# A change to a kernel

A Trainium2 kernel in Tile for eight cores. Each change is traced through the code before it is run; then its result is given, and at the end why.

## The inputs

From the reference program:

~~~python
D_MODEL = 1024
BATCH = 1
SEQ = 256
DEPTH = 2
GRID_W = 64
CTX_LEN = 256
MIX_WIDTH = D_MODEL
M_HEADS = 4
M_DV = MIX_WIDTH // (2 * M_HEADS)
M_DK = M_DV // 2
M_CHUNK = 128
A_HEADS = 8
A_KV_HEADS = 2
A_GROUP = A_HEADS // A_KV_HEADS
A_DH = (MIX_WIDTH - M_HEADS * M_DV) // A_HEADS
Q_BLOCK = 128
ROPE_THETA = 10000.0
D_FF = ((8 * D_MODEL // 3 + 127) // 128) * 128
N_EXPERTS = 8
TOP_K = 2
D_FF_EXPERT = 7 * D_MODEL // 2
EPS = 1e-6
SPLIT_SIZES = (M_HEADS * M_DK, M_HEADS * M_DK, M_HEADS * M_DV, M_HEADS * M_DV, 4 * M_HEADS,
               A_HEADS * A_DH, A_KV_HEADS * A_DH, A_KV_HEADS * A_DH)
D_IN = sum(SPLIT_SIZES)
kernel_name = 'hybrid_mlstm_gqa_moe_dit_prefix'
_drawn_inputs = setup_float32
def setup_float32(seed: int = 0) -> dict:
    key = jax.random.key(0)
    ks = jax.random.split(key, 26)
    D = D_MODEL
    n_dense = (DEPTH + 1) // 2
    n_moe = DEPTH // 2
    def nrm(k, shape, scale):
        return jax.random.normal(k, shape, jnp.float32) * scale
    f_bias = jnp.linspace(3.0, 6.0, M_HEADS, dtype=jnp.float32)
    mlstm_gate_b = jnp.concatenate([
        nrm(ks[8], (DEPTH, M_HEADS), 0.1),
        f_bias + nrm(ks[9], (DEPTH, M_HEADS), 0.1),
        nrm(ks[10], (DEPTH, M_HEADS), 0.1),
        f_bias + nrm(ks[11], (DEPTH, M_HEADS), 0.1)], axis=-1)
    return {
        'x': nrm(ks[0], (BATCH, SEQ, D), 1.0),
        'c': nrm(ks[1], (BATCH, D), 1.0),
        'ctx': nrm(ks[2], (BATCH, CTX_LEN, D), 1.0),
        'c_ctx': nrm(ks[3], (D,), 1.0),
        'ada_w': nrm(ks[4], (DEPTH, D, 6 * D), 0.5 * D ** -0.5),
        'ada_b': nrm(ks[5], (DEPTH, 6 * D), 0.02),
        'norm1_w': 1.0 + nrm(ks[6], (DEPTH, D), 0.02),
        'norm2_w': 1.0 + nrm(ks[7], (DEPTH, D), 0.02),
        'w_in': nrm(ks[12], (DEPTH, D, D_IN), D ** -0.5),
        'mlstm_gate_b': mlstm_gate_b,
        'mlstm_norm_w': 1.0 + nrm(ks[13], (DEPTH, M_HEADS * M_DV), 0.02),
        'q_norm_w': 1.0 + nrm(ks[14], (DEPTH, A_DH), 0.02),
        'k_norm_w': 1.0 + nrm(ks[15], (DEPTH, A_DH), 0.02),
        'w_out': nrm(ks[16], (DEPTH, MIX_WIDTH, D), MIX_WIDTH ** -0.5),
        'ffn_w_gate': nrm(ks[17], (n_dense, D, D_FF), D ** -0.5),
        'ffn_w_up': nrm(ks[18], (n_dense, D, D_FF), D ** -0.5),
        'ffn_w_down': nrm(ks[19], (n_dense, D_FF, D), D_FF ** -0.5),
        'moe_router': nrm(ks[20], (n_moe, D, N_EXPERTS), D ** -0.5),
        'moe_w_gate': nrm(ks[21], (n_moe, N_EXPERTS, D, D_FF_EXPERT), D ** -0.5),
        'moe_w_up': nrm(ks[22], (n_moe, N_EXPERTS, D, D_FF_EXPERT), D ** -0.5),
        'moe_w_down': nrm(ks[23], (n_moe, N_EXPERTS, D_FF_EXPERT, D), D_FF_EXPERT ** -0.5),
        'final_norm_w': 1.0 + nrm(ks[24], (D,), 0.02),
    }
def setup_float32(seed=0):
    import zlib
    import numpy as np
    out = dict(_drawn_inputs(seed))
    spreads = {}
    factors = {'norm1_w': 3.885,
     'norm2_w': 4.067,
     'mlstm_norm_w': 6.29,
     'q_norm_w': 8.0,
     'k_norm_w': 8.0,
     'final_norm_w': 2.856}
    for name, (base, spread) in spreads.items():
        noise = np.random.default_rng([zlib.crc32(name.encode()), seed]).standard_normal(out[name].shape)
        drawn = base * np.exp(spread * noise) if base else spread * noise
        out[name] = jnp.asarray(drawn.astype(out[name].dtype))
    for name, factor in factors.items():
        out[name] = (out[name] * factor).astype(out[name].dtype)
    return out
def setup_inputs():
    return {k: jnp.asarray(v).astype(jnp.bfloat16) for k, v in setup_float32(0).items()}
~~~

## The kernel

This version passes the check below. Parts that the changes do not touch are left out, as marked.

~~~python
from contextlib import ExitStack
import ml_dtypes
import numpy as np
from concourse import mybir
import concourse.bass as bass
BF = mybir.dt.bfloat16
F32 = mybir.dt.float32
F16 = mybir.dt.float16
ALU = mybir.AluOpType
ACT = mybir.ActivationFunctionType
AX = mybir.AxisListType
C = ("core_a", "core_b", "hbm")
GROUPS = [list(range(8))]
# ... lines 14 to 27 left out
def _consts():
# ... lines 29 to 41 left out
    t = np.arange(256)
    row = (t // 64).astype(np.float32)
    col = (t % 64).astype(np.float32)
    inv = (10000.0 ** (-np.arange(16, dtype=np.float32) / 16)).astype(np.float32)
    ang = np.concatenate([row[:, None] * inv, col[:, None] * inv], 1)
    cos, sin = np.cos(ang).astype(np.float32), np.sin(ang).astype(np.float32)
    pc = np.zeros((8, 128, 144), np.float32)
    pair = (np.arange(128) % 64) // 2
    for r in range(8):
        tt = slice(32 * r, 32 * r + 32)
        pc[r, :, 0:32] = cos[tt][:, pair].T
        pc[r, :, 32:64] = 1.0
        pc[r, :, 64:96] = sin[tt][:, pair].T
        h, d = r // 2, r % 2
        pc[r, 64 + d * 8 + h, 140] = 1.0
        pc[r, 64 + d * 8 + 4 + h, 141] = 1.0
        pc[r, 96 + d * 8 + 4 + h, 142] = 1.0
        pc[r, :, 130 + r] = 1.0
        for g in range(16):
            isf = (g // 4) % 2
            pc[r, g, 138] = 1.0 - isf
            pc[r, g, 139] = isf
    c["pc"] = pc
    al = np.zeros((2, 512, 512), bool)
    i = np.arange(256)
    for d in range(2):
        tri = (i[:, None] <= i[None, :]) if d == 0 else (i[:, None] >= i[None, :])
        al[d, :256, :256] = tri
        al[d, 256:, 256:] = tri
        al[d, 256:, :256] = True
    A = al.astype(np.float32)
    st = A.reshape(2, 4, 128, 512).transpose(0, 2, 1, 3).reshape(2, 128, 2048)
# ... lines 74 to 80 stand in the diff
    V, S, G, T = nc.vector, nc.scalar, nc.gpsimd, nc.tensor
    cst = _consts()
    dr = {k: nc.inline_tensor(np.ascontiguousarray(v), name="cst_" + k) for k, v in cst.items()}
    pid = nc.sync.partition_id()
    es = ExitStack()
    with es:
        P1 = es.enter_context(tc.tile_pool(name="persist", bufs=1))
        PS = es.enter_context(tc.tile_pool(name="ps", bufs=7, space=bass.MemoryType.PSUM))
        SL = es.enter_context(tc.tile_pool(name="slots", bufs=8))
        es.enter_context(tc.manual_schedule())
        es2 = ExitStack()
        AP_ = es2.enter_context(tc.tile_pool(name="acts", bufs=1))
        def bank(name):
            return PS.tile([128, 512], F32, name=name, tag="bank")
        def slot(name):
            return SL.tile([128, 6144], BF, name=name, tag="slot")
        def gate(t):
            G.memset(t[0:1, 0:1], 0.0)
        def exchange(parts, after=None, before=None):
            with tc.collective(replica_groups=GROUPS, shared_outs=[p[0] for p in parts], sems=len(parts)) as cc:
                if before is not None:
                    before()
                for j, (d, s_, kw) in enumerate(parts):
                    cc.remote_dma_broadcast_einops(d, s_, remote_sem=cc.sems[j], **kw)
                if after is not None:
                    after()
                for j, (d, s_, kw) in enumerate(parts):
                    cc.wait_inc(cc.sems[j], 16, acquire=[d])
        vc = AP_.tile([16, 128], BF, name="vc")
        vrows = AP_.tile([112, 128], BF, name="vrows")
        vrows2 = AP_.tile([96, 128], BF, name="vrows2")
        xin = AP_.tile([64, 1024], BF, name="xin", tag="hm")
# ... lines 113 to 116 left out
        def rows(t, at, n, ap):
            G.dma_start(out=t[at:at + n, :], in_=ap)
# ... lines 119 to 128 left out
        def load_win(i, ts, which, c0=0, c1=768, k0=0, k1=8):
            w = kp(ins["w_in"][i])
            b = (1552, 0, 768)[which]
            load(kview(ts[which], 768)[:, k0:k1, c0:c1], w[:, k0:k1, b + c0:b + c1])
# ... lines 133 to 146 left out
        S.preload_act_table_set("silu_and_others")
# ... lines 148 to 169 left out
        iotaf = f32c[:, 512:768]
        identb, onesb, ltrib = bfc[:, 0:128], bfc[:, 128:256], bfc[:, 768:896]
        ropeC, ropeS, gsel, eoh = pcs[:, 0:64], pcs[:, 64:128], pcs[64:128, 140:143], pcs[:, 130:138]
# ... lines 173 to 176 left out
        def zero(ps, n=512):
            T.matmul(ps[:, 0:n], lhsT=zr[:, 512:640], rhs=zr[:, 0:n], start=True, stop=True, skip_group_check=True)
        wbank = PS.tile([128, 512], F32, name="wbank", tag="wbank", bufs=1)
        def warm(n):
            for _ in range(n):
                T.matmul(wbank[:], lhsT=wz[:, 0:128], rhs=wz[:], start=True, stop=True)
        vec = P1.tile([128, 96], F32, name="vec")
        vecb = P1.tile([128, 112], F32, name="vecb")
        warm(WARM[0])
        pa0 = bank("pa0")
        zero(pa0, 16)
# ... lines 188 to 198 left out
        def ada_mm3(i, w, n):
# ... lines 200 to 205 left out
            V.tensor_reduce(mine[:], pa[:, 0:6 * n].rearrange("p (m t v) -> p m v t", m=n, t=3), AX.X, ALU.add)
            every = P1.tile([128, 8, n, 2], F32, name=f"every{i}{n}")
            return every[:].rearrange("p r m v -> p (r m) v"), (every[:], mine[:], dict(repeat="R p m v -> S p R m v"))
        def ada_mm(i, pa, w, n):
# ... lines 210 to 217 left out
            return every[:].rearrange("p r m v -> p (r m) v"), (every[:], mine[:], dict(repeat="R p m v -> S p R m v"))
        modt = {}
        def ada_bias(i, md, v0, n):
            V.tensor_tensor(md, md, vecb[:, 48 * i + 8 * v0:48 * i + 8 * v0 + 8 * n].unsqueeze(2).to_broadcast([128, 8 * n, 2]), ALU.add)
            for v in range(n):
                modt[i, v0 + v] = md[:, 8 * v:8 * v + 8, :]
        Acol = {}
        def ada_scale(i, j):
            A1 = P1.tile([128, 8, 2], F32, name=f"A1{i}{j}")
            wv = vecb[:, 96 + 8 * i:104 + 8 * i] if j == 0 else vec[:, 16 + 8 * i:24 + 8 * i]
            V.tensor_scalar_add(A1[:], modt[i, (1, 4)[j]], 1.0)
            V.tensor_tensor(A1[:], A1[:], wv.unsqueeze(2).to_broadcast([128, 8, 2]), ALU.mult)
# ... lines 230 to 233 left out
        warm(WARM[10])
        xt = PS.tile([128, 8, 64], BF, name="xt", tag="bank")
        ss = AP_.tile([64, 1], F32, name="ss")
        S.preload_act_table_set("natural_log_exp_and_others")
        S.activation(AP_.tile([64, 1024], BF, name="sqx", tag="scr")[:], xin[:], ACT.Square, accum_out=ss[:])
# ... lines 239 to 242 left out
        xT = P1.tile([128, 8, 64], F32, name="xT")
        h0 = AP_.tile([128, 8, 64], F32, name="h0", tag="h")
        def before_mods0():
# ... lines 246 to 248 left out
            for at, nm_ in ((60, "q_norm_w"), (62, "k_norm_w")):
                G.dma_start(out=vrows2[at:at + 2, :].rearrange("l (h f) -> l h f", h=2),
                            in_=ins[nm_][:, :].unsqueeze(1).to_broadcast([2, 2, 64]))
            G.dma_start(out=vrows2[80:82, 0:16], in_=ins["mlstm_gate_b"][:, :])
# ... lines 253 to 264 left out
        warm(WARM[1])
        prb = bank("prb")
        T.matmul(prb[:, 0:64], lhsT=ss[:].to_broadcast([64, 128]), rhs=identf[0:64, 0:64], start=True, stop=True)
        warm(WARM[12])
        V.tensor_copy(xT[:], xt[:])
        for k0 in (0, 4):
            ks = slice(k0, k0 + 4)
            V.tensor_tensor(h0[:, ks], xT[:, ks], vecb[:, 96 + k0:100 + k0].unsqueeze(2).to_broadcast([128, 4, 64]), ALU.mult)
            V.tensor_tensor(h0[:, ks], h0[:, ks], prb[:, 0:64].unsqueeze(1).to_broadcast([128, 4, 64]), ALU.mult)
        ada_bias(0, md0, 0, 2)
        G.tensor_copy(f32c[:, 128:768], bfc[:, 128:768])
# ... lines 276 to 278 left out
        def ln(v):
            return v.rearrange("p k (l n) -> p k l n", n=32)
        class Norm:
# ... lines 282 to 291 left out
            def feed(self, k0, k1):
                n = self.n
                S.activation(self.sq[:, k0:k1, 0:n], xT[:, k0:k1, 0:n], ACT.Square)
                for k in range(k0, k1):
                    T.matmul(self.pss[:, 0:n], lhsT=onesf, rhs=self.sq[:, k, 0:n], start=(self.seen == 0), stop=(self.seen == 7))
                    self.seen += 1
                if self.A is not None:
                    self.scale(k0, k1)
            def scale(self, k0, k1):
                n = self.n
                (V if self.sv else G).tensor_tensor(ln(self.h[:, k0:k1, 0:n]), ln(xT[:, k0:k1, 0:n]),
                                self.A[:, k0:k1, 0:n // 32].unsqueeze(3).to_broadcast([128, k1 - k0, n // 32, 32]), ALU.mult)
# ... lines 304 to 310 left out
            def split(self, sh, hl):
# ... lines 312 to 315 left out
                for k0 in range(0, 8, 2):
                    hv = self.h[:, k0:k0 + 2, 0:n]
                    V.tensor_tensor(hv, hv, r[:, 0:n].unsqueeze(1).to_broadcast([128, 2, n]), ALU.mult)
                    V.tensor_tensor(ln(hv), ln(hv), sh[:, k0:k0 + 2, 0:n // 32].unsqueeze(3).to_broadcast([128, 2, n // 32, 32]), ALU.add)
                    S.activation(hl[:, k0:k0 + 2, 0, 0:n], hv, ACT.Copy)
# ... lines 321 to 323 left out
        class Norm0:
            def split(self, sh, hl):
                sc = modt[0, 1]
                def lo(k0):
                    V.tensor_tensor(hl[:, k0:k0 + 2, 1, :].bitcast(F16), h0[:, k0:k0 + 2, :], hl[:, k0:k0 + 2, 0, :], ALU.subtract)
                for k0 in range(0, 8, 2):
                    hv = h0[:, k0:k0 + 2, :]
                    V.scalar_tensor_tensor(ln(hv), sc[:, k0:k0 + 2, :].unsqueeze(3).to_broadcast([128, 2, 2, 32]), 1.0, ln(hv),
                                           ALU.add, ALU.mult)
                    V.tensor_tensor(ln(hv), ln(hv), sh[:, k0:k0 + 2, :].unsqueeze(3).to_broadcast([128, 2, 2, 32]), ALU.add)
                    S.activation(hl[:, k0:k0 + 2, 0, :], hv, ACT.Copy)
# ... lines 335 to 338 left out
        G.memset(kz[:], 0.0)
        def mixer(i, need_ctx, nrm, win, wo, win_after, post):
            hl = AP_.tile([128, 8, 2, 64], BF, name="hl", tag="hl")
            nrm.split(modt[i, 0], hl)
            Wc, Wa, Wb = (kview(t, 768) for t in win)
            def wcol(c0, w):
                if c0 >= 1552:
                    return Wc[:, :, c0 - 1552:c0 - 1552 + w]
                if c0 >= 1536:
                    return wgt[:, :, 0:w]
                return Wa[:, :, c0:c0 + w] if c0 < 768 else Wb[:, :, c0 - 768:c0 - 768 + w]
            def proj(ps, sl, c0, w):
                W_ = wcol(c0, w)
                for k in range(8):
                    for t in range(2):
                        T.matmul(ps[0:w, sl * 64:sl * 64 + 64], lhsT=W_[:, k], rhs=term(t, hl[:, k, t, :]),
                                 start=(k == 0 and t == 0), stop=(k == 7 and t == 1))
            send = AP_.tile([128, 8, 4, 64], F32, name="send", tag="big2")
            G.memset(send[64:128, :, 3, :], 0.0)
            pB = bank("pB")
            zero(pB)
            cols = [(1552 + s * 128, 128) for s in range(6)] + [(1536, 16)]
            for k in range(8):
                for sl, (c0, w) in enumerate(cols):
                    for t in range(2):
                        T.matmul(pB[0:w, sl * 64:sl * 64 + 64], lhsT=wcol(c0, w)[:, k], rhs=term(t, hl[:, k, t, :]),
                                 start=False, stop=(k == 7 and t == 1), skip_group_check=True)
            if i == 0:
                for j in range(3):
                    V.tensor_copy(s3[:, :, j, :], silv)
                    if j < 2:
                        V.tensor_tensor(silv, silv, s3[:, :, j, :], ALU.subtract)
                vt = PS.tile([128, 96], BF, name="vt", tag="bank")
# ... lines 372 to 402 stand in the diff
            V.tensor_scalar(gm[:], gm[:], pcs[0:16, 139:140], None, ALU.mult)
# ... lines 404 to 413 stand in the diff
                V.tensor_tensor(ov, qk[sl_, 0:4, :], qr[sl_, 0:4, :], ALU.mult)
                V.tensor_tensor(send[64:128, 4 * p:4 * p + 4, 1, :], qk[sl_, 4:5, :].to_broadcast([64, 4, 64]),
                                qr[sl_, 4:5, :].to_broadcast([64, 4, 64]), ALU.mult)
# ... lines 417 to 426 stand in the diff
                G.tensor_copy(send[96:112, :, 3, :], gh[:].unsqueeze(1).to_broadcast([16, 8, 64]))
            exchange([(rec[:], send[:].rearrange("p s b (l n) -> p s b l n", l=2),
                       dict(rearrange="R p S b l n -> S p b l R n"))],
                     after=win_after, before=send_gates)
            sg = AP_.tile([128, 4, 64], F32, name="sg")
            def outgate():
                pC = bank("pC")
                for s in range(4):
                    proj(pC, s, 1024 + s * 128, 128)
                return pC
            def outgate2(pC):
                V.tensor_scalar(sg[:], pC[:, 0:256].rearrange("p (s n) -> p s n", s=4), -80.0, -1.0, ALU.max, ALU.mult)
                S.activation(sg[:], sg[:], ACT.Exp)
                S.activation(sg[:], sg[:], ACT.Ln, bias=1.0)
                S.activation(sg[:], sg[:], ACT.Exp, scale=-1.0)
                V.tensor_tensor(sg[:], vec[:, 40 + 4 * i:44 + 4 * i].unsqueeze(2).to_broadcast([128, 4, 64]), sg[:], ALU.mult)
            if i == 1:
                pC = outgate()
            warm(WARM[2 + 4 * i])
            if i == 1:
                outgate2(pC)
            rv = rec[:].rearrange("p b l r n -> p b l (r n)")
            nt = 4 if need_ctx else 2
            tbs = range(nt)
            def sbs_of(tb):
                return (0, 1, 2, 3) if tb < 2 else (2, 3)
            def tok(p0, p1, blk, tb):
                return rv[p0:p1, blk, tb // 2, 128 * (tb % 2):128 * (tb % 2) + 128]
            kzv = kz[:].rearrange("p j (l n) -> p j l n", l=2)
            V.tensor_copy(kzv[64:128, 1], rv[64:128, 1])
            S.activation(kzv[0:64, 0], rv[0:64, 1], ACT.Copy)
# ... lines 458 to 473 left out
            def att_max(tb):
                V.tensor_reduce(nm[:, tb:tb + 1], pSs[tb][:, (0 if tb < 2 else 256):512], AX.X, ALU.max, negate=True)
# ... lines 476 to 483 left out
            V.tensor_reduce(Bc[:], pbv, AX.X, ALU.add)
# ... lines 485 to 488 left out
            for tb in range(4):
                T.matmul(pu[:, tb * 128:(tb + 1) * 128], lhsT=uc[:, tb:tb + 1].to_broadcast([128, 128]), rhs=identf,
                         start=True, stop=True)
            att_max(0)
            if need_ctx:
# ... lines 494 to 497 left out
            for tb in tbs:
                a, b = (0, 512) if tb < 2 else (256, 512)
                V.tensor_tensor_reduce(scr[:, a:b], pu[:, a:b], M_ts[:, tb, a:b], 1.0, 0.0, ALU.add, ALU.max,
                                       Mc[:, tb:tb + 1])
            Mn = AP_.tile([128, 4], BF, name="Mn")
            V.tensor_scalar(Mn[:, 0:nt], Mc[:, 0:nt], -1.0, None, ALU.mult)
# ... lines 504 to 507 left out
            G.memset(vm[:, :, 128:129], 1.0)
            G.memset(va[:, :, 64:128], 1.0)
# ... lines 510 to 512 left out
            S.activation(vm[:, :, 0:128], pvm[:].rearrange("p (t n) -> p t n", t=4), ACT.Copy)
# ... lines 514 to 516 left out
            S.activation(va[:, :, 0:64], pva[:, 0:256].rearrange("p (t n) -> p t n", t=4), ACT.Copy)
            Pa = AP_.tile([128, 4, 512], F32, name="Pa", tag="Pa")
            def att_exp(sb):
                n = 256 if (sb < 2 or not need_ctx) else 512
                pS = bank("pS")
                T.matmul(pS[:, 0:n], lhsT=kz[:, 1, sb * 128:(sb + 1) * 128], rhs=rv[:, 0, 0:n // 256], start=True, stop=True)
                for tb in range(n // 128):
                    T.matmul(pS[:, tb * 128:(tb + 1) * 128], lhsT=nm[:, tb:tb + 1].to_broadcast([128, 128]), rhs=identb,
# ... lines 525 to 527 left out
            def lstm_exp(sb):
                n = 256 if (sb < 2 or not need_ctx) else 512
# ... lines 530 to 533 left out
                for tb in range(n // 128):
                    T.matmul(pm[:, tb * 128:(tb + 1) * 128], lhsT=Mn[:, tb:tb + 1].to_broadcast([128, 128]), rhs=identb,
                             start=False, stop=True, skip_group_check=True)
                S.activation(Pm[:, sb, 0:n], pm[:, 0:n], ACT.Exp, bias=uc[:, sb:sb + 1])
                V.tensor_tensor(Pm[:, sb, 0:n], Pm[:, sb, 0:n], psm[:, 0:n], ALU.mult)
# ... lines 539 to 546 left out
            G.memset(s2[:, :, 1, :], 0.0)
            hm = AP_.tile([128, 4, 128], F32, name="hm", tag="hm")
            dn = AP_.tile([128, 4], F32, name="dn")
            def lstm_out(half):
# ... lines 551 to 559 left out
                V.scalar_tensor_tensor(d2, pov[:, :, 128], -1.0, d2, ALU.mult, ALU.max)
                V.reciprocal(d2, d2)
                V.tensor_tensor(hm[:, 2 * half:2 * half + 2, :], pov[:, :, 0:128],
                                d2.unsqueeze(2).to_broadcast([128, 2, 128]), ALU.mult)
            rla = AP_.tile([64, 512], F32, name="rla", tag="scr")
            pO = bank("pO")
            def att_out():
                for sb in (2, 3, 0, 1):
                    n = 256 if (sb < 2 or not need_ctx) else 512
# ... lines 569 to 571 left out
            if need_ctx:
# ... lines 573 to 575 left out
            for l in range(nt // 2):
                V.tensor_tensor(s2[0:64, :, 1, 32 * l:32 * l + 32], pO[0:64, 256 * l:256 * l + 256].rearrange("p (r n) -> p r n", r=8),
                                rla[:, 256 * l:256 * l + 256].rearrange("p (r n) -> p r n", r=8), ALU.mult)
# ... lines 579 to 581 left out
            for l in range(nt // 2):
                S.activation(s2[:, :, 0, 32 * l:32 * l + 32],
                             pt[:, 256 * l:256 * l + 256].rearrange("p (r n) -> p r n", r=8), ACT.Copy)
            if i == 0:
                mdB, partB = ada_mm3(0, adaB, 4)
            if not need_ctx:
                G.memset(s2[:, :, 0, 32:64], 0.0)
            r2 = AP_.tile([128, 8, 2, 64], F32, name="r2", tag="r2")
            if i == 0:
                pC = outgate()
                outgate2(pC)
                mod1.append(ada_mm3(1, kview(ada1, 768), 6))
            warm(WARM[3 + 4 * i])
            exchange([(r2[:], s2[:], dict(rearrange="R p S b n -> S p R b n"))] + ([partB] if i == 0 else []), after=post.after)
            n = 64 if need_ctx else 32
# ... lines 597 to 599 left out
            V.tensor_tensor(ym[:, :, 0:n], r2v[:, :, 0, 0, 0:n], r2v[:, :, 1, 0, 0:n], ALU.add)
# ... lines 601 to 605 left out
            warm(WARM[13])
            for p in range(2):
                av = r2v[0:64, :, p, 1, 0:n]
                sl_ = slice(64 * p, 64 * p + 64)
                V.tensor_copy(yl[sl_, 4:8, 0, 0:n], av)
                if p == 0:
                    V.tensor_tensor(yl[sl_, 4:8, 1, 0:n].bitcast(F16), av, yl[sl_, 4:8, 0, 0:n], ALU.subtract)
                else:
                    ya = AP_.tile([64, 4, 64], BF, name="ya")
                    V.tensor_copy(ya[:, :, 0:n], av)
                    V.tensor_tensor(yl[sl_, 4:8, 1, 0:n].bitcast(F16), av, ya[:, :, 0:n], ALU.subtract)
            V.tensor_tensor(ym[:, :, 0:n], ym[:, :, 0:n], sg[:, :, 0:n], ALU.mult)
            rstd(sqm[:, :, 0:n], pzv, 128)
            V.tensor_tensor(ym[:, :, 0:n], ym[:, :, 0:n], sqm[:, :, 0:n], ALU.mult)
            V.tensor_copy(yl[:, 0:4, 0, 0:n], ym[:, :, 0:n])
            V.tensor_tensor(yl[:, 0:4, 1, 0:n].bitcast(F16), ym[:, :, 0:n], yl[:, 0:4, 0, 0:n], ALU.subtract)
            if i == 0:
                ada_bias(0, mdB, 2, 4)
                ada_scale(0, 1)
            pw = [bank("pw0"), bank("pw1")]
            for t in pw:
                zero(t, 256)
            WOv = kview(wo, 768)
            for ks in ((4, 8), (0, 4)):
                for m in range(8):
                    Wm = WOv[:, :, m * 128:(m + 1) * 128] if m < 6 else wor[:, :, (m - 6) * 128:(m - 5) * 128]
                    for k in range(*ks):
                        for t in range(2):
                            T.matmul(pw[m // 4][:, (m % 4) * 64:(m % 4) * 64 + n], lhsT=Wm[:, k], rhs=term(t, yl[:, k, t, 0:n]),
                                     start=False, stop=(k == 3 and t == 1), skip_group_check=True)
            pwv = [t[:, 0:256].rearrange("p (m n) -> p m n", m=4) for t in pw]
            tmp = AP_.tile([128, 8, 64], F32, name="tmp")
            for m0, m1 in ((0, 4), (4, 6), (6, 8)):
                ms = slice(m0, m1)
# ... lines 640 to 646 stand in the diff
        wo0, go_wo0 = load_wo(0)
        wgu = slot("wgu")
        wdn = slot("wdn")
        ffx = slot("ffx")
        ada1 = slot("ada1")
        WG, WU = (wgu[:, 2816 * j:2816 * j + 2816].rearrange("p (k f) -> p k f", k=8) for j in range(2))
        WD = wdn[:, 0:3072].rearrange("p (m f) -> p m f", m=3)
        ft = ((0, 128), (128, 256), (256, 352))
        def after_e1():
            gate(win0[2][:, 256:768])
            load_win(0, win0, 2, 256, 768)
            load_ada(0, adaB, 2048, 512)
            go_wo0()
            load(WG, kp(ins["ffn_w_gate"][0]))
            load(WU, kp(ins["ffn_w_up"][0]))
            for m, (a, b) in enumerate(ft):
                load(WD[0:b - a, m, :], ins["ffn_w_down"][0, a:b, :])
            load_ada(1, kview(ada1, 768), 0, 768)
            load(rt[:], ins["moe_router"][0].rearrange("(k p) e -> p k e", p=128))
        n2 = {}
        mod1 = []
        def feed2(a, b):
            if a == 0:
                n2[0] = Norm(AP_, 64, Acol[0, 1])
            n2[0].feed(a, b)
        mixer(0, True, Norm0(), win0, wo0, after_e1, Post(None, feed2))
        win1 = slots_win(1)
        wo1, go_wo1 = load_wo(1)
        hl = AP_.tile([128, 8, 2, 64], BF, name="hl", tag="hl")
        n2[0].split(modt[0, 3], hl)
        S.preload_act_table_set("silu_and_others")
        warm(WARM[4])
# ... lines 679 to 682 left out
            for j in range(3):
                load_win(1, win1, j)
            load_wgt(1)
            go_wo1()
        md1, part1 = mod1[0]
        exchange([(HA[j], hl[:, 2 * j:2 * j + 2], dict(repeat="R p k t n -> S p R k t n")) for j in range(4)] + [part1],
                 after=after_h)
        aT = AP_.tile([128, 3, 2, 512], BF, name="aT", tag="Pa")
        for m, (a, b) in enumerate(ft):
            w = b - a
            pgt = bank("pgt")
            pup = bank("pup")
            for kh in range(4):
                for (ps, W_) in ((pgt, WG), (pup, WU)):
                    for k in range(2):
                        for t in range(2):
                            T.matmul(ps[0:w, :], lhsT=W_[:, 2 * kh + k, a:b], rhs=term(t, HA[kh][:, :, k, t, :]),
                                     start=(kh == 0 and k == 0 and t == 0), stop=(kh == 3 and k == 1 and t == 1),
                                     skip_group_check=True)
            fe = AP_.tile([128, 512], F32, name="fe", tag="fe", bufs=2)
            S.activation(fe[0:w, :], pgt[0:w, :], ACT.Silu)
            V.tensor_tensor(fe[0:w, :], fe[0:w, :], pup[0:w, :], ALU.mult)
            S.activation(aT[0:w, m, 0, :], fe[0:w, :], ACT.Copy)
            V.tensor_tensor(aT[0:w, m, 1, :].bitcast(F16), fe[0:w, :], aT[0:w, m, 0, :], ALU.subtract)
            if m == 1:
                ada_bias(1, md1, 0, 6)
                ada_scale(1, 0)
                ada_scale(1, 1)
        S.preload_act_table_set("natural_log_exp_and_others")
        f4 = lambda ap: ap.rearrange("p (s m n) -> p s m n", s=8, m=2)
        ffv = ffx[:].bitcast(F32)
# ... lines 714 to 720 stand in the diff
                pds[m] = bank("pd")
            for kk in kks:
                a, b = ft[kk]
                for t in range(2):
                    T.matmul(pds[m][:], lhsT=WD[0:b - a, kk, m * 128:(m + 1) * 128], rhs=term(t, aT[0:b - a, kk, t, :]),
                             start=(kk == 0 and t == 0), stop=(kk == 2 and t == 1), skip_group_check=True)
        for m in range(3):
            down(m, (0, 1))
        nrm1 = Norm(AP_, 64, Acol[1, 0])
        moe_slots = [slot(f"moe{j}") for j in range(4)]
        def load_moe(j, t):
            f0 = 256 * j
            load(t[:, 0:2048].rearrange("p (k f) -> p k f", k=8), kp(ins["moe_w_gate"][0, 0])[:, :, f0:f0 + 256])
            load(t[:, 2048:4096].rearrange("p (k f) -> p k f", k=8), kp(ins["moe_w_up"][0, 0])[:, :, f0:f0 + 256])
            load(t[:, 4096:6144].rearrange("p (j f) -> p j f", j=2),
                 ins["moe_w_down"][0, 0, f0:f0 + 256, :].rearrange("(j p) f -> p j f", p=128))
        def after_p3():
            gate(moe_slots[0])
# ... lines 739 to 772 stand in the diff
            for j in range(4, 6):
                t = slot(f"moe{j}")
                moe_slots.append(t)
                load_moe(j, t)
        n2b = {}
        def after_e2b():
            for j in range(6, 8):
                t = slot(f"moe{j}")
                moe_slots.append(t)
                if j == 6:
                    gate(t)
                load_moe(j, t)
        MP = {}
        def feed4(a, b):
            if a == 0:
                n2b[0] = Norm(P1, 32, Acol[1, 1])
            n2b[0].feed(a, b)
        mixer(1, False, nrm1, win1, wo1, after_e1b, Post(after_e2b, feed4))
        es2.close()
        SB = es.enter_context(tc.tile_pool(name="slotsb", bufs=5))
# ... lines 793 to 799 stand in the diff
                T.matmul(plg[0:32, 0:8], lhsT=term(t, hl[:, k, t, 0:32]), rhs=rt[:, k, :], start=(k == 0 and t == 0), stop=(k == 7 and t == 1))
        ptk = PS.tile([128, 1024], BF, name="ptk", tag="bank")
# ... lines 802 to 809 stand in the diff
        V.max(top[:], lg[:])
# ... lines 811 to 816 stand in the diff
        wf = MA.tile([32, 8], F32, name="wf")
        w2 = MA.tile([32, 8], F32, name="w2")
        V.tensor_scalar(w2[:], lg[:], top[:, 1:2], gt[:, 1:2], ALU.is_equal, ALU.mult)
        V.tensor_scalar(wf[:], lg[:], top[:, 0:1], gt[:, 0:1], ALU.is_equal, ALU.mult)
        V.tensor_tensor(wf[:], wf[:], w2[:], ALU.add)
        S.preload_act_table_set("silu_and_others")
        hall = MA.tile([128, 2, 1024], BF, name="hall", tag="t4a")
        wall = MA.tile([128, 2, 8], F32, name="wall")
        def after_pay():
            for j in range(8, NG):
                t = SB.tile([128, 6144], BF, name=f"moeb{j}", tag="slotb") if j < 13 else slot(f"moe{j}")
                moe_slots.append(t)
                if j == 8:
                    gate(t)
                load_moe(j, t)
        exchange([(hall[:], pay[:], dict(repeat="R (a b) f -> S (R b) a f", sizes={"a": 2})),
                  (wall[:], wf[:], dict(repeat="R (a b) f -> S (R b) a f", sizes={"a": 2}))], after=after_pay)
# ... lines 834 to 842 stand in the diff
        V.tensor_reduce(wsf[:], wx[:], AX.X, ALU.add)
        mk = MA.tile([128, 2], BF, name="mk")
        V.tensor_scalar(mk[:], wsf[:], 0.0, None, ALU.is_gt)
        T.matmul(pp[:, 0:1], lhsT=ltrib, rhs=mk[:, 0:1], start=True, stop=True)
        T.matmul(pp[:, 1:2], lhsT=onesb, rhs=mk[:, 0:1], start=True, stop=False)
        T.matmul(pp[:, 1:2], lhsT=ltrib, rhs=mk[:, 1:2], start=False, stop=True)
        T.matmul(pp[:, 2:3], lhsT=onesb, rhs=mk[:, 0:1], start=True, stop=False)
        T.matmul(pp[:, 2:3], lhsT=onesb, rhs=mk[:, 1:2], start=False, stop=True)
        cnt = MA.tile([128, 1], mybir.dt.int32, name="cnt")
        V.tensor_scalar(cnt[:], pp[:, 2:3], 1.0, None, ALU.max)
        pos = MA.tile([128, 2], F32, name="pos")
# ... lines 854 to 860 stand in the diff
        ne = nc.tensor.value_load(cnt[0:1, 0:1], min_val=1, max_val=256)
        sr = T.shape_register(0)
        T.move_shape([sr], [[(1, ne)]])
        def mm(o, lhsT, rhs, start, stop):
# ... lines 865 to 872 stand in the diff
            ov = Xe[:, 2 * q:2 * q + 2, :].rearrange("p k n -> p (k n)")
            if q % 2:
                V.tensor_copy(ov, px[:])
            else:
                S.activation(ov, px[:], ACT.Copy)
        pgu = pgu + [wbank]
        SelT = MA.tile([128, 2, 2, 128], BF, name="SelT")
        gsl = MA.tile([128, 2], F32, name="gsl")
        NTT = 2 * NG
        aes = {}
        def gateup(f):
            t = moe_slots[f // 2]
            j = f % 2
            ps = pgu[f % 3]
            for u in range(2):
                W_ = t[:, 2048 * u:2048 * u + 2048].rearrange("p (k f) -> p k f", k=8)
                for k in range(8):
                    mm(ps[:, 256 * u:256 * u + 256], W_[:, k, j * 128:(j + 1) * 128], Xe[:, k, :], k == 0, k == 7)
            fe = MA.tile([128, 256], F32, name="fem", tag="fem", bufs=3)
            S.activation(fe[:], ps[:, 0:256], ACT.Silu)
            ae = MA.tile([128, 256], BF, name="ae", tag="ae", bufs=4)
            V.tensor_tensor(ae[:], fe[:], ps[:, 256:512], ALU.mult)
            aes[f] = ae
        def downp(f):
            W_ = moe_slots[f // 2][:, 4096:6144].rearrange("p (j f) -> p j f", j=2)[:, f % 2]
            for m in range(8):
                mm(py[m // 2][:, (m % 2) * 256:(m % 2) * 256 + 256], W_[:, m * 128:(m + 1) * 128], aes[f][:], False, f == NTT - 1)
        for f in range(NTT):
            gateup(f)
            if f >= 2:
                downp(f - 2)
            if f == NTT - 1:
                pst = PS.tile([128, 1024], BF, name="pst", tag="bank")
                for hf in range(2):
                    for a in range(2):
                        T.transpose(pst[:, (2 * hf + a) * 128:(2 * hf + a + 1) * 128], Sel[:, a, hf * 128:(hf + 1) * 128], identb)
                S.activation(SelT[:].rearrange("p h a n -> p (h a n)"), pst[:, 0:512], ACT.Copy)
                pgs = bank("pgs")
                for hf in range(2):
                    for a in range(2):
                        T.matmul(pgs[:, 2 * hf:2 * hf + 2], lhsT=Sel[:, a, hf * 128:(hf + 1) * 128], rhs=wsp[:, a, :], start=(a == 0), stop=(a == 1))
                V.tensor_reduce(gsl[:], pgs[:, 0:4].rearrange("p (h t) -> p h t", h=2), AX.X, ALU.add)
# ... lines 915 to 920 left out
        E = (lambda o, i_, sc=None: S.activation(o, i_, ACT.Copy) if sc is None else S.activation(o, i_, ACT.Copy, scale=sc),
             lambda o, i_, sc=None: V.tensor_copy(o, i_) if sc is None else V.tensor_scalar(o, i_, sc, None, ALU.mult))
        def st1(q):
            E[q % 2](yT[:, 2 * q:2 * q + 2, :].rearrange("p k n -> p (k n)"), py[q][:])
# ... lines 925 to 931 left out
        def st3(q):
# ... lines 933 to 937 left out
            for j in range(2):
                m = q * 2 + j
                ov = acc4[:, m // 4, :, m % 4, :].rearrange("p s (a b) -> p a s b", a=2)
                E[j](ov, pc_[:, j * 256:(j + 1) * 256].rearrange("p (a s b) -> p a s b", a=2, s=8))
# ... lines 942 to 953 left out
        S.preload_act_table_set("natural_log_exp_and_others")
        warm(WARM[9])
        exchange([(r4[j][:], acc4[:, j], dict(rearrange="R p S m n -> S p R m n")) for j in range(2)])
# ... lines 957 to 960 left out
        for k0 in (0, 4):
            ks = slice(k0, k0 + 4)
# ... lines 963 to 965 left out
            V.tensor_tensor(fin[:, ks], pr4[:, 0:128].rearrange("p (m n) -> p m n", m=4),
                            modt[1, 5][:, k0:k0 + 4, 0:1].to_broadcast([128, 4, 32]), ALU.mult)
            V.tensor_tensor(xT[:, ks, 0:32], xT[:, ks, 0:32], fin[:, ks], ALU.add)
            S.activation(sqf[:, ks], xT[:, ks, 0:32], ACT.Square)
            V.tensor_tensor(fin[:, ks], xT[:, ks, 0:32], vec[:, 32 + k0:36 + k0].unsqueeze(2).to_broadcast([128, 4, 32]), ALU.mult)
# ... lines 971 to 978 left out
        S.activation(fsb[0][:], pf[0][0:32, :], ACT.Copy, scale=rf[:, 0:1])
        V.tensor_scalar(fsb[1][:], pf[1][0:32, :], rf[:, 0:1], None, ALU.mult)
        oall = [MA.tile([128, 2, 512], BF, name=f"oall{j}", tag=("t4b", "t4c")[j]) for j in range(2)]
        exchange([(oall[j][:], fsb[j][:], dict(repeat="R (a b) f -> S (R b) a f", sizes={"a": 2})) for j in range(2)])
        ov = out[0].rearrange("(r a b) (j d) -> j a r b d", r=8, a=2, j=2)
        for j in range(2):
            for a in range(2):
                (nc.sync if a else nc.scalar).dma_start(out=ov[j, a], in_=oall[j][:, a, :])
~~~

## The check

Each version is built for the chip and then run in the instruction-level simulator with its race detector on. The run must end, and the outputs must be finite and agree with the reference within bounds. A version can fail by a data race, a semaphore race, a deadlock, NaN or inf, wrong values, a read of memory that it has not written, or a refusal by the build. The simulator fills memory that was never written with NaN and refuses most reads of bytes that still belong to an earlier tile. Tile gives a tile its slot at its first write; tiles of one tag take their slots in the order in which the code first writes them, while other ready work may be reordered; a deadlock over slots is found when the kernel is built.

## Change 1, to the kernel above

~~~diff
--- before.py
+++ after.py
@@ -74,7 +74,7 @@
     ts = A.transpose(0, 2, 1).reshape(2, 4, 128, 512).transpose(0, 2, 1, 3).reshape(2, 128, 2048)
     c["A"] = np.concatenate([st, (1 - st) * NEG, (1 - ts) * NEG], 2).astype(bf)
     return c
-WARM = (6, 5, 16, 3, 16, 3, 14, 12, 3, 6, 4, 3, 10, 4)
+WARM = (6, 5, 16, 3, 16, 3, 14, 12, 14, 6, 4, 5, 10, 4, 7, 1, 6, 4)
 def kernel(tc, ins, outs):
     nc = tc.nc
     out = outs[0]
@@ -372,31 +372,32 @@
                 T.transpose(vt[:], vrows2[:], identb[0:96, 0:96])
                 V.tensor_copy(vec[:, 16:82], vt[:, 16:82])
             pBv = pB[:].rearrange("p (s n) -> p s n", s=8)
-            pA = bank("pA")
-            for s in range(4):
-                proj(pA, s, s * 128, 128)
-            pAv = pA[:].rearrange("p (s n) -> p s n", s=8)
+            pA = [bank("pA0"), bank("pA1")]
+            pAv = [t[:, 0:256].rearrange("p (s n) -> p s n", s=4) for t in pA]
             qk = AP_.tile([128, 5, 64], F32, name="qk")
             qs = AP_.tile([128, 5, 64], F32, name="qs")
             qr = AP_.tile([128, 5, 64], F32, name="qr")
             S.activation(qs[:], pBv[:, 0:5, :], ACT.Square)
             V.tensor_scalar(qk[:, 0:4, :], pBv[:, 0:4, :], vec[:, 60 + i:61 + i], 0.125, ALU.mult, ALU.mult)
             V.tensor_scalar(qk[:, 4:5, :], pBv[:, 4:5, :], vec[:, 62 + i:63 + i], None, ALU.mult)
+            for s in (0, 1):
+                proj(pA[0], s, s * 128, 128)
             pq = bank("pq")
             T.matmul(pq[:, 0:320], lhsT=blkf, rhs=qs[:], start=True, stop=True)
             pr = bank("pr")
             T.matmul(pr[:, 0:320], lhsT=swapf, rhs=qk[:], start=True, stop=True)
-            for s in range(4, 8):
-                proj(pA, s, s * 128, 128)
+            for s in range(2, 8):
+                proj(pA[s // 4], s % 4, s * 128, 128)
             g0 = AP_.tile([16, 64], F32, name="g0")
             V.tensor_scalar(g0[:], pBv[0:16, 6, :], vec[0:16, 80 + i:81 + i], None, ALU.add)
             ga = AP_.tile([16, 64], F32, name="ga")
             V.scalar_tensor_tensor(ga[:], g0[:], -1.0, g0[:], ALU.mult, ALU.max)
+            for kv in range(2):
+                S.activation(send[0:64, 4 * kv:4 * kv + 4, 3, :],
+                             pBv[64 * kv:64 * kv + 64, 5:6, :].to_broadcast([64, 4, 64]), ACT.Copy)
             S.activation(ga[:], ga[:], ACT.Exp, scale=-1.0)
             S.activation(ga[:], ga[:], ACT.Ln, bias=1.0)
             rstd(qr[:], pq[:, 0:320].rearrange("p (s n) -> p s n", s=5), 64)
-            V.tensor_tensor(qs[:], pr[:, 0:320].rearrange("p (s n) -> p s n", s=5),
-                            ropeS.unsqueeze(1).to_broadcast([128, 5, 64]), ALU.mult)
             V.tensor_tensor(qk[:], qk[:], ropeC.unsqueeze(1).to_broadcast([128, 5, 64]), ALU.mult)
             gm = AP_.tile([16, 64], F32, name="gm")
             V.scalar_tensor_tensor(gm[:], g0[:], 0.0, ga[:], ALU.min, ALU.subtract)
@@ -404,10 +405,9 @@
             V.scalar_tensor_tensor(gm[:], g0[:], pcs[0:16, 138:139], gm[:], ALU.mult, ALU.add)
             gh = AP_.tile([16, 64], BF, name="gh")
             V.tensor_copy(gh[:], gm[:])
+            V.tensor_tensor(qs[:], pr[:, 0:320].rearrange("p (s n) -> p s n", s=5),
+                            ropeS.unsqueeze(1).to_broadcast([128, 5, 64]), ALU.mult)
             V.tensor_tensor(qk[:], qk[:], qs[:], ALU.add)
-            for kv in range(2):
-                S.activation(send[0:64, 4 * kv:4 * kv + 4, 3, :],
-                             pBv[64 * kv:64 * kv + 64, 5:6, :].to_broadcast([64, 4, 64]), ACT.Copy)
             for p in range(2):
                 ov = send[64:128, :, 0, :].rearrange("p (c2 q) n -> p c2 q n", q=2)[:, :, p, :]
                 sl_ = slice(64 * p, 64 * p + 64)
@@ -417,10 +417,11 @@
             for p in range(2):
                 for j, (blk, sc) in enumerate(((0, 0.125), (1, 1.0))):
                     ov = send[0:64, :, blk, :].rearrange("p (t hp d) n -> p t hp d n", t=2, hp=2)[:, :, p]
-                    S.activation(ov, pAv[64 * p:64 * p + 64, 2 * j:2 * j + 2, :].unsqueeze(2).to_broadcast([64, 2, 2, 64]),
+                    S.activation(ov, pAv[0][64 * p:64 * p + 64, 2 * j:2 * j + 2, :].unsqueeze(2).to_broadcast([64, 2, 2, 64]),
                                  ACT.Copy, scale=sc)
             ov = send[:, :, 2, :].rearrange("p (h d) n -> p h d n", d=2)
-            S.activation(ov, pAv[:, 4:8, :].unsqueeze(2).to_broadcast([128, 4, 2, 64]), ACT.Copy)
+            S.activation(ov[:, 0:2], pAv[1][:, 0:2, :].unsqueeze(2).to_broadcast([128, 2, 2, 64]), ACT.Copy)
+            V.tensor_copy(ov[:, 2:4], pAv[1][:, 2:4, :].unsqueeze(2).to_broadcast([128, 2, 2, 64]))
             rec = AP_.tile([128, 4, 2, 8, 32], F32, name="rec", tag="big1")
             def send_gates():
                 G.tensor_copy(send[64:80, :, 3, :], gm[:].unsqueeze(1).to_broadcast([16, 8, 64]))
@@ -640,7 +641,11 @@
                 V.tensor_tensor(ln(tmp[:, ms, 0:n]), ln(pwv[m0 // 4][:, m0 % 4:m0 % 4 + m1 - m0, 0:n]),
                                 modt[i, 2][:, ms, 0:n // 32].unsqueeze(3).to_broadcast([128, m1 - m0, n // 32, 32]), ALU.mult)
                 V.tensor_tensor(xT[:, ms, 0:n], xT[:, ms, 0:n], tmp[:, ms, 0:n], ALU.add)
+                if not need_ctx:
+                    warm(WARM[15])
                 post.feed(m0, m1)
+            if not need_ctx:
+                warm(WARM[16])
         class Post:
             def __init__(self, after, feed):
                 self.after, self.feed = after, feed
@@ -714,7 +719,10 @@
         s3t = [AP_.tile([128, 8, 2, 64], F32, name=f"s3t{q}", tag=("s2", "r2")[q])[:] for q in range(2)]
         s3t += [f4(ffv[:, 1024 * q:1024 * q + 1024]) for q in range(2)]
         r3t = [AP_.tile([128, 8, 2, 64], F32, name=f"r3t{q}", tag=("Pm", "big1", "vmt")[q])[:] for q in range(3)]
-        r3t.append(f4(ffv[:, 2048:3072]))
+        fm = lambda ap: ap.rearrange("p (m s n) -> p m s n", s=8, m=2)
+        s3t[3], r3l = fm(ffv[:, 1024:2048]), fm(ffv[:, 2048:3072])
+        pieces = [(2 * q, 2 * q + 2, s3t[q], r3t[q]) for q in range(3)]
+        pieces += [(6 + j, 7 + j, s3t[3][:, j].unsqueeze(2), r3l[:, j].unsqueeze(2)) for j in range(2)]
         pds = {}
         def down(m, kks):
             if m not in pds:
@@ -739,34 +747,37 @@
             for j in (3, 0, 1):
                 load_moe(j, moe_slots[j])
         acc = AP_.tile([128, 8, 64], F32, name="acc")
-        for q in range(4):
-            for m in (2 * q, 2 * q + 1):
+        for m0, m1, sp, _ in pieces:
+            for m in range(m0, m1):
                 down(m, (2,) if m < 3 else (0, 1, 2))
                 pv = pds[m][:].rearrange("p (r n) -> p r n", r=8)
-                S.activation(s3t[q][:, :, m % 2, :], pv, ACT.Copy)
-        with tc.collective(replica_groups=GROUPS, shared_outs=list(r3t), sems=4) as cc:
+                S.activation(sp[:, :, m - m0, :], pv, ACT.Copy)
+        with tc.collective(replica_groups=GROUPS, shared_outs=[p[3] for p in pieces], sems=5) as cc:
             def snd(q):
-                cc.remote_dma_broadcast_einops(r3t[q], s3t[q], remote_sem=cc.sems[q], rearrange="R p S m n -> S p R m n")
+                cc.remote_dma_broadcast_einops(pieces[q][3], pieces[q][2], remote_sem=cc.sems[q], rearrange="R p S m n -> S p R m n")
             def rcv(q):
-                cc.wait_inc(cc.sems[q], 16, acquire=[r3t[q]])
+                cc.wait_inc(cc.sems[q], 16, acquire=[pieces[q][3]])
             snd(0)
             snd(1)
             rcv(0)
             snd(2)
             rcv(1)
             snd(3)
+            rcv(2)
+            snd(4)
             after_p3()
-            rcv(2)
             rcv(3)
+            rcv(4)
         nrm1.sv = True
-        for q in range(4):
+        for q, (k0, k1, _, rp) in enumerate(pieces):
             warm(WARM[5] if q < 3 else WARM[11])
-            k0 = 2 * q
-            V.tensor_reduce(acc[:, k0:k0 + 2, :], r3t[q].rearrange("p r m n -> p m n r"), AX.X, ALU.add)
-            V.tensor_tensor(ln(acc[:, k0:k0 + 2, :]), ln(acc[:, k0:k0 + 2, :]),
-                            modt[0, 5][:, k0:k0 + 2, :].unsqueeze(3).to_broadcast([128, 2, 2, 32]), ALU.mult)
-            V.tensor_tensor(xT[:, k0:k0 + 2, :], xT[:, k0:k0 + 2, :], acc[:, k0:k0 + 2, :], ALU.add)
-            nrm1.feed(k0, k0 + 2)
+            ks = slice(k0, k1)
+            V.tensor_reduce(acc[:, ks, :], rp.rearrange("p r m n -> p m n r"), AX.X, ALU.add)
+            V.tensor_tensor(ln(acc[:, ks, :]), ln(acc[:, ks, :]),
+                            modt[0, 5][:, ks, :].unsqueeze(3).to_broadcast([128, k1 - k0, 2, 32]), ALU.mult)
+            V.tensor_tensor(xT[:, ks, :], xT[:, ks, :], acc[:, ks, :], ALU.add)
+            nrm1.feed(k0, k1)
+        warm(WARM[14])
         def after_e1b():
             gate(moe_slots[2])
             load_moe(2, moe_slots[2])
@@ -793,7 +804,6 @@
         MA = es.enter_context(tc.tile_pool(name="moe", bufs=1))
         hl = MA.tile([128, 8, 2, 64], BF, name="hlm", tag="hlm")
         n2b[0].split(modt[1, 3][:, :, 0:1], hl)
-        S.preload_act_table_set("natural_log_exp_and_others")
         plg = bank("plg")
         for k in range(8):
             for t in range(2):
@@ -802,8 +812,7 @@
         for k in range(8):
             T.transpose(ptk[0:32, k * 128:(k + 1) * 128], hl[:, k, 0, 0:32], identb)
         pay = MA.tile([32, 1024], BF, name="pay", tag="t2a")
-        for j in range(2):
-            S.activation(pay[:, 512 * j:512 * j + 512], ptk[0:32, 512 * j:512 * j + 512], ACT.Copy)
+        warm(WARM[17])
         lg = MA.tile([32, 8], F32, name="lg")
         V.tensor_copy(lg[:], plg[0:32, 0:8])
         top = MA.tile([32, 8], F32, name="top")
@@ -811,6 +820,8 @@
         gt = MA.tile([32, 2], F32, name="gt")
         V.tensor_tensor(gt[:, 0:1], top[:, 1:2], top[:, 0:1], ALU.subtract)
         S.activation(gt[:, 1:2], gt[:, 0:1], ACT.Exp)
+        S.activation(pay[:, 0:512], ptk[0:32, 0:512], ACT.Copy)
+        V.tensor_copy(pay[:, 512:1024], ptk[0:32, 512:1024])
         V.tensor_scalar_add(gt[:, 0:1], gt[:, 1:2], 1.0)
         V.reciprocal(gt[:, 0:1], gt[:, 0:1])
         V.tensor_tensor(gt[:, 1:2], gt[:, 1:2], gt[:, 0:1], ALU.mult)
@@ -834,9 +845,11 @@
         pp = bank("pp")
         pgu = [bank(f"pgu{j}") for j in range(2)]
         py = [bank(f"py{j}") for j in range(4)]
-        for t in pgu + py + [wbank]:
+        for t in py:
             zero(t)
         warm(WARM[8])
+        for t in pgu + [wbank]:
+            zero(t)
         wx = MA.tile([128, 2, 8], F32, name="wx")
         V.tensor_tensor(wx[:], wall[:], eoh.unsqueeze(1).to_broadcast([128, 2, 8]), ALU.mult)
         wsf = MA.tile([128, 2], F32, name="wsf")
@@ -854,7 +867,7 @@
         V.scalar_tensor_tensor(pos[:], pp[:, 0:2], 1.0, mk[:], ALU.add, ALU.mult)
         Sel = MA.tile([128, 2, 256], BF, name="Sel")
         for a in range(2):
-            (V, G)[a].tensor_scalar(Sel[:, a, :], iotaf, pos[:, a:a + 1], None, ALU.is_equal)
+            V.tensor_scalar(Sel[:, a, :], iotaf, pos[:, a:a + 1], None, ALU.is_equal)
         wsp = MA.tile([128, 2, 2], BF, name="wsp")
         V.tensor_copy(wsp[:, :, 0], wsf[:])
         V.tensor_tensor(wsp[:, :, 1], wsf[:], wsp[:, :, 0], ALU.subtract)
@@ -865,8 +878,9 @@
             T.matmul(o.shape_from_register(sr), lhsT=lhsT, rhs=rhs.shape_from_register(sr), start=start, stop=stop,
                      skip_group_check=True)
         Xe = MA.tile([128, 8, 256], BF, name="Xe", tag="t4b")
+        pxs = pgu + [wbank, bank("px3")]
         for q in range(4):
-            px = (pgu + [wbank])[q % 3]
+            px = pxs[q]
             for k in (2 * q, 2 * q + 1):
                 for a in range(2):
                     mm(px[:, (k % 2) * 256:(k % 2) * 256 + 256], hall[:, a, k * 128:(k + 1) * 128], Sel[:, a, :], a == 0, a == 1)
~~~

### Trace

Step 1. The hunks in order.
- WARM grows from 14 to 18 entries (indices 0 to 17).
- Mixer front: `pA` becomes `pA0` and `pA1` (tag "bank", 256 columns each). Projections, the `kv` copies into `send[0:64, :, 3]` and the `ropeS` product move.
- Send copies: `pAv[0]` and `pAv[1]`; `ov[:, 2:4]` goes to V.
- Mixer end: warm calls when `not need_ctx`.
- FFN pieces: the fourth pair becomes two single-m pieces over `ffv[:, 1024:3072]`, laid out "(m s n)".
- FFN exchange: 5 semaphores, new send/receive order, a loop over `pieces`, a warm after it.
- MoE head: a preload removed; the `pay` copies moved, one of them to V; `warm(WARM[17])`.
- MoE zeroing: `py` first, `pgu + [wbank]` after the warm.
- `Sel` entirely on V.
- `pxs = pgu + [wbank, bank("px3")]`, with `px = pxs[q]`.

Step 2. WARM. The largest index used is 17 and the tuple has 18 entries. `warm` writes only `wbank` from `wz`. The new calls come before `wbank` is zeroed for the MoE, so they cannot disturb the zeros.

Step 3. Mixer banks. Does a second pA bank exhaust the seven "bank" slots? First writes run in the order pB, vt (i = 0), pA0, pq, pr, pA1: six in this stretch. All these tiles are read in the same stretch, with no later first write needed before those reads. No cycle appears in the printed lines. Whether left-out code holds further banks here cannot be seen.

Step 4. pA contents. `for s in (0, 1)` writes columns 0:64 and 64:128 of pA0. Later s = 2, 3 write 128:256 of pA0, and s = 4..7 write `pA[1]` at (s % 4) * 64. Each group opens with start on k = 0, t = 0, which clears bits over the bank but keeps data (the Trainium skill, PSUM page). The earlier groups have finished, so their values stand. Readers take `pAv[0][64p:64p+64, 2j:2j+2]`, i.e. slots 0,1 for j = 0 and 2,3 for j = 1, and `pAv[1]` slots 0:2 and 2:4, formerly 4:8. The mapping is preserved.

Step 5. `V.tensor_copy(ov[:, 2:4], pAv[1][:, 2:4, :]...)` beside the S read of the same bank: a collision? Tile serializes two engines on one bank within a tensor, so the two reads are ordered. The output is SBUF fp32 with one PSUM input, which is legal for V. `ov` is [128, 4, 2, 64]; 0:2 and 2:4 cover all of it.

Step 6. The moved `kv` copies read `pBv` slot 5, complete after the pB loop, and write `send[0:64]`; the memset covers `send[64:128, :, 3]`. These are disjoint. `qs` is overwritten by the `ropeS` product after `pq` has read it; Tile tracks that write-after-read, and the product still precedes `V.tensor_tensor(qk[:], qk[:], qs[:], ALU.add)`.

Step 7. FFN pieces. `s3t` starts with 2 entries and gains f4 of 0:1024 and 1024:2048; entry 3 is then replaced by `fm(ffv[:, 1024:2048])`, [128, 2, 8, 64]. `s3t[3][:, j].unsqueeze(2)` is [128, 8, 1, 64], as is `r3l[:, j]` over 2048:3072. ffx holds 6144 BF = 3072 F32, so the bound is met. First trip: m = 0, 1 write m - m0 = 0, 1. The fourth takes m0 = 6, m1 = 7; the last m0 = 7, m1 = 8. All eight m are produced once.

Step 8. Semaphores. `snd(0..4)` use `cc.sems[0..4]`, one per piece, and each is awaited once by `rcv(0..4)` at 16 with its own region. No two pieces share a semaphore, and every send precedes its receive in the code. Sources (1024:2048) and destinations (2048:3072) do not overlap. The reduce loop runs `nrm1.feed(0,2), (2,4), (4,6), (6,7), (7,8)`; `feed` loops per k, so `seen` still reaches 7 on the eighth matmul.

Step 9. Removed preload. Is another set active at `ACT.Exp` of `gt`? After the silu set, `S.preload_act_table_set("natural_log_exp_and_others")` follows the FFN, and the printed lines load nothing else before the router; the next silu preload comes after `wf`. The Exp keeps its set.

Step 10. `pay`. S takes 0:512 and V takes 512:1024 of `ptk`, a single BF bank; Tile orders the two. The V copy reads PSUM BF at an aligned address and writes SBUF. Both halves precede the exchange that sends `pay`.

Step 11. Zeroing. Each of `py`, `pgu` and `wbank` is still zeroed before its first `mm`. `Sel` on V reads `iotaf` and `pos` in SBUF, which is legal.

Step 12. Slots at px3. Live "bank" tiles are pp, pgu0, pgu1 and py0..py3: seven. px3 is an eighth, first written at q = 3. pp's last readers are `V.tensor_scalar(cnt[:], pp[:, 2:3], ...)` and `V.scalar_tensor_tensor(pos[:], pp[:, 0:2], ...)`, both ahead of `Sel` and so of every px matmul. px3 therefore takes pp's slot, with no cycle. `pst` and then `pgs` take the same slot later, since px3's reader finishes before them. No deadlock.

Step 13. Contents of px3. Which of its columns are written before they are read? Its only writer is `mm(px[:, (k % 2) * 256:(k % 2) * 256 + 256], hall..., Sel[:, a, :], a == 0, a == 1)`. `mm` wraps the output and rhs in `shape_from_register(sr)`, and `T.move_shape([sr], [[(1, ne)]])` sets the shape to ne columns. `ne` is loaded from `cnt`, the number of the 256 tokens with a positive weight for this core's expert.
- q = 0: pgu0, zeroed; the columns past ne hold 0.
- q = 1: pgu1, zeroed, likewise.
- q = 2: wbank, zeroed, likewise.
- q = 3: px3. k = 6 writes columns 0..ne-1 and k = 7 writes 256..256+ne-1. No `zero` names px3; both zero loops name only `py` and `pgu + [wbank]`.

The reader for q = 3 is the odd branch, `V.tensor_copy(ov, px[:])`, over all 512 columns. Columns ne..255 and 256+ne..511 have never been written in this tile. The start flag clears bits, not data, and writes nothing outside the output.

Step 14. Could ne be 256 everywhere? Two experts per token give about 512 selections over eight experts, a mean of 64, so at most two cores could reach 256. At least six cores read unwritten columns. With ne near 64, about 384 of 512 columns are affected. The slot last belonged to pp, which wrote only columns 0:3, so what is read there belongs to earlier tiles of the bank or is the NaN fill. Previously q = 3 used `q % 3 = 0`, the zeroed pgu0.

Step 15. Weighing. The PSUM slots, semaphores, piece shapes and activation set close on printed lines. The one certain fault is the full-width copy out of px3 after register-shaped matmuls, on every schedule and on most cores. The read itself is met before any consequence in `Xe` could show up as NaN or wrong output. The forecast is a refused read of memory this tile has not written.

Verdict before the run: it reads memory that it has not written, or goes out of bounds (chance of passing: 3 in 100).

### Result

The version read memory that it had not written, or went out of bounds.

~~~text
concourse.bass_interp.WorkerFailure: Worker process crashed during simulation: 1 (exit code 1), 2 (exit code 1), 3 (exit code 1), 4 (exit code 1), 5 (exit code 1), 6 (exit code 1), 7 (exit code 1), 8 (exit code 1)
Worker 1 raised RuntimeError: Attempt to read data for psum tensor px3_2447 (id: 101) accessed memory that's potentially conflicting with
- pd_1411 (line 94, id: 59)
- pO_2036 (line 94, id: 85)
- ptk_2320 (line 811, 
~~~

## Trying a fix

Steps 13 and 14 found it. The message refuses a read of `px3_2447` (id 101) over bytes of `pd_1411` (59), `pO_2036` (85) and `ptk_2320` before it is cut; workers 1 to 8 crashed. A repair must zero all 512 columns before the register-shaped matmuls.

~~~diff
--- before.py
+++ after.py
@@ -880,4 +880,5 @@
         Xe = MA.tile([128, 8, 256], BF, name="Xe", tag="t4b")
         pxs = pgu + [wbank, bank("px3")]
+        zero(pxs[3])
         for q in range(4):
             px = pxs[q]
~~~

`zero(pxs[3])` writes all 512 columns, so `V.tensor_copy(ov, px[:])` finds zeros past `ne`, as in the other three banks. The first write of `px3` now comes earlier, but the readers of `pp` stand before it in the code, so the slot still frees and seven banks suffice. The later start flags keep the data. What remains is a race or wrong value that the crash hid, perhaps in the five-piece exchange; steps 7 and 8 hold there. Chance of passing: 88 in 100.

The patched version passed the check.

The pass confirms that the first full-width read of `px3` was the fault the check met, and that one slot serves `pp` and then `px3`; the patched version was not run on a chip. The patch cures the read and keeps the change, for one more zero matmul. The cause's "must zero all 512 columns" is too strong: columns past `ne` in each half would do, or a copy cut to `ne`.

## Why change 1 failed

The rule is the check's own: most reads of bytes that still belong to an earlier tile are refused. Before the change, the zeroed pgu0 served q = 3.

On a chip (not run) the copy would put stale values into `Xe` columns past `ne`. The printed reads of `Xe` are the `mm` calls in `gateup`, again cut to `ne`, so by the printed code nothing consumes them. By those lines the patch changes no result there; it removes the read of columns that `px3` never wrote.

The trace in hindsight. The forecast was right, and step 13 decided it; step 14's count, at most two cores with 256 columns, holds. The patched version's pass settles, as far as the check goes, the slots and semaphores of steps 3, 8 and 12. Steps 3 and 9 rested partly on left-out lines, so step 15 says too much when it has the slots and the activation set "close on printed lines". Step 12's "`pst` and then `pgs` take the same slot later" is a guess, as pgu slots may also be free by then.

To carry over. When a tile is swapped for a new one behind register-shaped matmuls that write only part of it, check that every column that a later read covers is written in the new tile first, by a zeroing or otherwise, or cut that read to the written columns.
